# A change to a kernel

A Trainium2 kernel in raw Bass. Each change is traced through the code before it is run; then its result is given, and at the end why.

## The inputs

From the reference program:

~~~python
D_MODEL = 1024
BATCH = 1
SEQ = 1024
DEPTH = 2
DEC_BATCH = 1
DEC_SEQ = 32
PAST_LEN = 512
CHUNK = 64
N_MIXERS = 2
N_ATT = (DEPTH + N_MIXERS - 1) // N_MIXERS
N_REC = DEPTH // N_MIXERS
EPS = 1e-6
N_HEADS = 8
ATT_WIDTH = D_MODEL
HEAD_DIM = ATT_WIDTH // N_HEADS
N_KV_HEADS = 2
GROUP = N_HEADS // N_KV_HEADS
KV_WIDTH = N_KV_HEADS * HEAD_DIM
IDX_HEADS = 8
IDX_DIM = 128
MAX_SELECT = 256
QBLK = 128
ROPE_THETA = 10000.0
ATT_SCALE = HEAD_DIM ** -0.5
IDX_SCALE = (IDX_HEADS * IDX_DIM) ** -0.5
ATT_IN = 2 * ATT_WIDTH + 2 * KV_WIDTH + IDX_HEADS * IDX_DIM + IDX_DIM + IDX_HEADS
REC_HEADS = 8
REC_DK = 128
REC_DV = D_MODEL // REC_HEADS
REC_KW = REC_HEADS * REC_DK
REC_WIDTH = REC_HEADS * REC_DV
REC_IN = 2 * REC_KW + 2 * REC_WIDTH
kernel_name = 'dsa_hgrn2_streaming_step'
_drawn_inputs = setup_inputs
def setup_inputs(seed: int = 0) -> dict:
    key = jax.random.key(seed)
    ks = jax.random.split(key, 14)
    nrm = lambda kk, shape, scale: jax.random.normal(kk, shape, jnp.float32) * scale
    return {
        'x_prompt': nrm(ks[0], (BATCH, SEQ, D_MODEL), 1.0),
        'x_sample': nrm(ks[1], (DEC_BATCH, DEC_SEQ, D_MODEL), 1.0),
        'cache_k': nrm(ks[2], (N_ATT, DEC_BATCH, PAST_LEN, N_KV_HEADS, HEAD_DIM), 1.0),
        'cache_v': nrm(ks[3], (N_ATT, DEC_BATCH, PAST_LEN, N_KV_HEADS, HEAD_DIM), 1.0),
        'cache_kidx': nrm(ks[4], (N_ATT, DEC_BATCH, PAST_LEN, IDX_DIM), 1.0),
        'state_rec': nrm(ks[5], (N_REC, DEC_BATCH, REC_HEADS, REC_DK, REC_DV), 0.3),
        'norm_w': 1.0 + nrm(ks[6], (DEPTH, D_MODEL), 0.02),
        'final_norm_w': 1.0 + nrm(ks[7], (D_MODEL,), 0.02),
        'att_w_in': nrm(ks[8], (N_ATT, D_MODEL, ATT_IN), D_MODEL ** -0.5),
        'att_w_out': nrm(ks[9], (N_ATT, ATT_WIDTH, D_MODEL), ATT_WIDTH ** -0.5),
        'rec_w_in': nrm(ks[10], (N_REC, D_MODEL, REC_IN), D_MODEL ** -0.5),
        'rec_w_out': nrm(ks[11], (N_REC, REC_WIDTH, D_MODEL), REC_WIDTH ** -0.5),
        'rec_gnorm_w': 1.0 + nrm(ks[12], (N_REC, REC_HEADS, REC_DV), 0.02),
        'rec_lb_logits': nrm(ks[13], (N_REC, REC_KW), 0.5),
    }
def setup_inputs(seed=0):
    import zlib
    import numpy as np
    out = dict(_drawn_inputs(seed))
    spreads = {}
    factors = {'state_rec': 7.621, 'final_norm_w': 2.863, 'rec_gnorm_w': 5.538}
    for name, (base, spread) in spreads.items():
        noise = np.random.default_rng([zlib.crc32(name.encode()), seed]).standard_normal(out[name].shape)
        drawn = base * np.exp(spread * noise) if base else spread * noise
        out[name] = __import__('jax').numpy.asarray(drawn.astype(out[name].dtype))
    for name, factor in factors.items():
        out[name] = (out[name] * factor).astype(out[name].dtype)
    return out
~~~

## The kernel

This version passes the check below. Parts that the changes do not touch are left out, as marked.

~~~python
from contextlib import ExitStack
import numpy as np
import concourse.bass as bass
from concourse import mybir
ALU = mybir.AluOpType
ACT = mybir.ActivationFunctionType
AX = mybir.AxisListType
F32 = mybir.dt.float32
F32R = mybir.dt.float32r
BF16 = mybir.dt.bfloat16
U32 = mybir.dt.uint32
U8 = mybir.dt.uint8
P = 128
# ... lines 14 to 16 left out
T = SEQ + DEC
NT = (T + P - 1) // P
SAMPLE = NT - 1
CW = T // 3
EPS = 1e-6
HEADS, KVH, GROUP, HD = 8, 2, 4, 128
# ... lines 23 to 32 left out
W_SLOTS = 3
TILES = [KI0] + [QI0 + P * i for i in range(IH)] + [K0 + P * i for i in range(KVH)]
for _i in range(HEADS):
    TILES += [Q0 + P * _i, Z0 + P * _i]
RH, DK, DV = 8, 128, 128
REC_Q, REC_F, REC_V, REC_Z = range(4)
REC_TILES = [(_part, _head) for _head in range(RH) for _part in (REC_F, REC_Q, REC_V, REC_Z)]
REC_SLOTS = 3
LEVELS = 6
G_FLOOR = 1.0e-19
def rows(t):
    return DEC if t == SAMPLE else P
def span(t):
    return slice(t * P, t * P + rows(t))
def keys(t):
    return KEYS_S if t == SAMPLE else P * (t + 1)
class Space:
    def __init__(self, nc, start):
        self.nc, self.at = nc, start
    def __call__(self, name, shape, dt=F32):
        t = self.nc.alloc_sbuf_tensor_at(name, shape, dt, offset=self.at)
        size = (2 if dt == BF16 else 4) * int(np.prod(shape[1:]))
        self.at += (size + 31) // 32 * 32
        return t
BIG = KT * T * 4
def build(nc, io):
    with ExitStack() as ctx:
        def sem(name):
            return ctx.enter_context(nc.semaphore(name))
        ps = [ctx.enter_context(nc.psum_tensor(f"bank{i}", [P, 512], F32)) for i in range(4)]
        wide = ctx.enter_context(nc.psum_tensor("wide", [P, 4, 512], F32))
        space = Space(nc, (nc.sbuf_base + 31) // 32 * 32)
        ident = space("ident", [P, P])
        columns = space("columns", [P, 4, KT])
        half = space("minus_half", [P, 1])
# ... lines 68 to 70 left out
        S = dict(io=io, sem=sem, ps=ps, wide=wide, ident=ident, columns=columns, half=half, stats=stats,
                 lo_at=lo_at, third_at=third_at, rest_at=rest_at)
        S["hn_hi"] = Space(nc, hi_at)("hn_hi", [P, KT, T], F32R)
        S["hn_lo"] = Space(nc, lo_at)("hn_lo", [P, KT, T], F32R)
        S["gT"] = Space(nc, third_at)("qiT_zT_gT", [P, KT, T])
        S["pT"] = Space(nc, hi_at)("pT", [P, 2, 8, GROUP, P])
        S["wf_raw"] = Space(nc, hi_at)("wf_raw", [P, KT, D])
        S["wf_lo"] = Space(nc, hi_at)("wf_lo", [P, KT, D], F32R)
        S["wf_hi"] = Space(nc, lo_at)("wf_hi", [P, KT, D], F32R)
        S["rw_raw"] = Space(nc, third_at)("rw_raw", [P, REC_SLOTS, KT, P])
        S["rw_lo"] = Space(nc, third_at)("rw_lo", [P, REC_SLOTS, KT, P], F32R)
        S["rw_hi"] = Space(nc, third_at + REC_SLOTS * KT * P * 4)("rw_hi", [P, REC_SLOTS, KT, P], F32R)
        S["rec_raw_in"] = [sem(f"rec_raw_in{i}") for i in range(REC_SLOTS)]
        S["rec_hi_done"], S["rec_lo_done"] = sem("rw_hi"), sem("rw_lo")
        S["q_dram"] = nc.dram_tensor("q_rotated", (HEADS, HD, T), F32, kind="Internal").ap()
        S["h_dram"] = nc.dram_tensor("residual", (T, D), F32, kind="Internal").ap()
        S["g_dram"] = nc.dram_tensor("gated", (RH, DV, T), F32, kind="Internal").ap()
        space = Space(nc, rest_at)
        S["kT"] = space("kT", [P, KVH, T])
        S["kiT"] = space("kiT", [P, T])
        S["v"] = space("v", [P, NT, KVH * HD])
        S["kTs"] = space("kT_sample", [P, KVH, KEYS_S])
        S["cv"] = space("cache_v", [P, PAST // P, KVH * HD])
        S["score"] = space("score", [P, sum(keys(t) for t in range(2, NT))])
        S["open"] = space("open_mask", [P, 3 * P])
        v_at = space.at - (3 * P + sum(keys(t) for t in range(2, NT)) - PAST // P * 384) * 4
        S["wv_raw"] = Space(nc, v_at)("wv_raw", [P, KT, VW])
        S["wv_lo"] = Space(nc, v_at)("wv_lo", [P, KT, VW], F32R)
        w_at = space.at
# ... lines 100 to 106 stand in the diff
        S["wo_raw"] = Space(nc, w_at)("wo_raw", [P, KT, D])
        S["wo_lo"] = Space(nc, w_at)("wo_lo", [P, KT, D], F32R)
        assert w_at + KT * D * 4 <= space.at
        ni = NT - 2
        S["counts"] = space("counts", [P, 2 * ni])
        S["limits"] = space("limits", [P, 3, ni])
        S["sel"] = space("select_state", [P, 5, ni])
        S["bits"] = space("bits", [P, 3, ni], U32)
        S["marks"] = space("marks", [P, 2, D], BF16)
        S["ranks"] = space("ranks", [P, D])
        S["wo_hi0_at"] = space.at
        S["wo_hi"] = [Space(nc, at)(f"wo_hi{n}", [P, KT, 512], F32R) for n, at in enumerate((space.at, rest_at))]
        S["wo_hi_done"], S["wo_lo_done"] = sem("wo_hi"), sem("wo_lo")
        S["raw_in"] = [sem(f"raw_in{i}") for i in range(W_SLOTS)]
        S["w_hi_done"], S["w_lo_done"] = sem("w_hi"), sem("w_lo")
        S["tables_in"], S["cache_in"] = sem("tables_in"), sem("cache_in")
        project_and_attend(nc, S, space)
        out_recur_final(nc, S)
def split_normed(dve, S, layer, bank, g, t, tr_ready, count, hi_done, lo_done, act_hi_done=None):
    r = rows(t)
# ... lines 127 to 129 left out
    hi = S["hn_hi"][:, 4 * g:4 * g + 4, span(t)]
# ... lines 131 to 136 left out
    for k in range(4):
        last = dve.scalar_tensor_tensor(S["hn_lo"][:, 4 * g + k, span(t)], x[:, k], w[:, k:k + 1],
# ... lines 139 to 144 left out
        last = pe.matmul(out, l, r, start=n == 0, stop=n == len(passes) - 1)
# ... lines 146 to 149 left out
def out_weights_lo(engine, S, c):
    (ks, cols), n = weight_pieces()[c], c // 2
    engine.wait_ge(S["wo_hi_done"], c + 1)
    engine.tensor_tensor(S["wo_lo"][:, ks, cols], S["wo_raw"][:, ks, cols], S["wo_hi"][n][:, ks, :].bitcast(F32),
# ... lines 154 to 163 left out
def token_block(t):
    return (slice(T - P, T), slice(P - DEC, P)) if t == SAMPLE else (span(t), slice(0, P))
def weight_pieces():
    return [(slice(4 * g, 4 * g + 4), slice(512 * n, 512 * (n + 1))) for n in range(2) for g in range(2)]
def output_product(pe, S, g_parts, w_parts, t, n, u):
    if t == SAMPLE:
# ... lines 170 to 173 left out
        return last
    return product(pe, S["ps"][u % 4][:], [lambda k, x=x: x[:, t % 2, k, :] for x in g_parts],
                   [lambda k, x=x: x[n][:, k, :] for x in w_parts])
def norm_stats_pool(pool, stats, half, t, squares_ready, count, pool_order, rstd_ready):
    r = rows(t)
    pool.wait_ge(squares_ready, count)
    pool.tensor_scalar(stats[0:r, 1, t:t + 1], stats[0:r, 0, t:t + 1], 1.0 / D, EPS, ALU.mult,
                       ALU.add).then_inc(pool_order, 1)
    pool.wait_ge(pool_order, t + 1)
    pool.tensor_tensor(stats[0:r, 2, t:t + 1], stats[0:r, 1, t:t + 1], half[0:r, :],
                       ALU.pow).then_inc(rstd_ready, 1)
def token_rows(io, t):
    if t == SAMPLE:
        return io["x_sample"][0]
    return io["x_prompt"][0, span(t), :]
def cached_keys(score):
    return score[:, 0:PAST // P * 384].rearrange("p (b c) -> p b c", b=PAST // P)
def project_and_attend(nc, S, space):
    swapped = space("swapped", [P, 3, CW])
    relu = space("relu", [P, 2, 512])
# ... lines 194 to 199 stand in the diff
        @block.sync
        def _(sp):
            for stage in stages:
                stage["sync"](sp)
        @block.tensor
        def _(pe):
            for stage in stages:
                stage["tensor"](pe)
        @block.scalar
        def _(act):
            for stage in stages:
                stage["scalar"](act)
        @block.gpsimd
        def _(pool):
            for stage in stages:
                stage["gpsimd"](pool)
        @block.vector
        def _(dve):
            for stage in stages:
                stage["vector"](dve)
def input_norm(nc, S):
    io, sem, ps, wide = S["io"], S["sem"], S["ps"], S["wide"]
    stats, half, ident, columns = S["stats"], S["half"], S["ident"], S["columns"]
# ... lines 223 to 231 left out
    space = Space(nc, S["third_at"])
# ... lines 233 to 267 left out
    def scalar(act):
        def upper(t):
            for g in range(2):
                act.wait_ge(tr_ready, 2 * t + g + 1)
                act.copy(S["hn_hi"][:, 4 * g:4 * g + 4, span(t)], transposed(t, g)).then_inc(hi_done, 1)
# ... lines 273 to 298 left out
    def gpsimd(pool):
        pool.memset(half[:], -0.5).then_inc(half_ready, 1)
        pool.wait_ge(half_ready, 1)
        for t in range(NT):
            norm_stats_pool(pool, stats, half, t, squares_ready, t + 1, mean_ready, rstd_ready)
            if 0 <= t - FIRST_WEIGHT - 2 < W_SLOTS:
                split_weights_lo(pool, S, t - FIRST_WEIGHT - 2)
    def vector(dve):
# ... lines 307 to 315 left out
        for t in range(NT):
            if t + 1 < NT:
                scale(t + 1)
            for g in range(2):
                dve.wait_ge(hi_done, 2 * t + g + 1)
                at = slice(4 * g, 4 * g + 4)
                dve.tensor_tensor(S["hn_lo"][:, at, span(t)], transposed(t, g),
                                  S["hn_hi"][:, at, span(t)].bitcast(F32), ALU.subtract).then_inc(lo_done, 1)
# ... lines 324 to 360 left out
def attention_project(nc, S):
    io, sem, ps, wide, hn = S["io"], S["sem"], S["ps"], S["wide"], (S["hn_hi"], S["hn_lo"])
    zT, kT, kiT, v, ident, q_dram = S["gT"], S["kT"], S["kiT"], S["v"], S["ident"], S["q_dram"]
# ... lines 364 to 366 left out
    tiles, SLOTS = TILES, W_SLOTS
    itiles = list(range(2, NT))
    at, off = {}, 0
    for t in itiles:
        at[t] = off
        off += keys(t)
    units = []
    for c, col in enumerate(tiles):
        if col == K0 + P:
            for t in itiles:
                for piece in range((keys(t) + 511) // 512):
                    units += [("score", h, piece, t) for h in range(IH)]
        if Z0 <= col < QI0:
            units += [("gate", c, part, zT[:, (col - Z0) // P]) for part in range(3)]
        elif col < K0:
            units += [("q", c, part, col // P) for part in range(3)]
        else:
            target = kiT[:] if col == KI0 else qiT[:, (col - QI0) // P] if col >= QI0 else kT[:, (col - K0) // P]
            units += [("rope", c, part, target) for part in range(3)]
    N = len(units)
    dves = [u[0] == "rope" for u in units]
    n_act = list(range(N + 1))
    n_dve = [sum(dves[:i]) for i in range(N + 1)]
    n_rope = [sum(u[0] in ("rope", "q") for u in units[:i]) for i in range(N + 1)]
    n_q = [sum(u[0] == "q" for u in units[:i]) for i in range(N + 1)]
    n_score = [sum(u[0] == "score" for u in units[:i]) for i in range(N + 1)]
    first_score = next(i for i, u in enumerate(units) if u[0] == "score")
    last_of_tile = {u[1]: i for i, u in enumerate(units) if u[0] != "score"}
# ... lines 395 to 400 stand in the diff
    for i, u in enumerate(units):
        if i > rope_last:
            time += 3850
            counted_after[i] = min(BITS, time // PACE)
    first_gate = min(i for i, u in enumerate(units) if u[0] == "gate")
    rows_before = {first_gate + 3 + 3 * t: t for t in range(NT)}
    def rotated(i):
        kind, c, part, target = units[i]
        return relu[:, n_q[i] % 2, 0:CW] if kind == "q" else target[:, part * CW:(part + 1) * CW]
    const_in, cache_in, raw_in = S["tables_in"], S["cache_in"], S["raw_in"]
    cache_tr, cache_out = sem("cache_tr"), sem("cache_out")
    lo_done, v_read = S["w_lo_done"], S["v_read"]
    q_stored = [sem("q_stored0"), sem("q_stored1")]
    acc_ready = sem("acc_ready")
    act_read, dve_read = sem("act_read"), sem("dve_read")
    sin_done, cos_done, rope_done, ki_s_done = sem("sin_done"), sem("cos_done"), sem("rope_done"), sem("ki_s_done")
    scored, order = sem("scored"), sem("select_order")
    proposed, act_counted = sem("proposed"), sem("act_counted")
    k_tr, k_out, stored, open_done = sem("k_tr"), sem("k_out"), [sem("stored0"), sem("stored1")], sem("open_done")
    v_stored = sem("v_stored")
# ... lines 421 to 430 left out
    if True:
        def sync(sp):
            def load(c):
                if c >= SLOTS:
                    sp.wait_ge(acc_ready, last_of_tile[c - SLOTS] + 1)
                sp.dma_start(raw[:, c % SLOTS], w_in[:, :, tiles[c]:tiles[c] + P]).then_inc(raw_in[c % SLOTS], 16)
            def store_q(c, parts):
                for i, (kind, tile, part, head) in enumerate(units):
                    if kind == "q" and tile == c and part in parts:
                        sp.wait_ge(rope_done, n_rope[i + 1])
                        sp.dma_start(q_dram[head, :, part * CW:(part + 1) * CW],
                                     relu[:, n_q[i] % 2, 0:CW]).then_inc(q_stored[n_q[i] % 2], 16)
            def store_rows(t):
                sp.wait_ge(k_out, t + 1)
                src = k_rows[0:rows(t), t % 2, :]
                if t == SAMPLE:
                    k_dst, ki_dst = io["k_sample"][0, 0], io["kidx_sample"][0, 0]
                else:
                    k_dst, ki_dst = io["k_prompt"][0, 0, span(t)], io["kidx_prompt"][0, 0, span(t)]
                sp.dma_start(k_dst.rearrange("t h d -> t (h d)"), src[:, 0:256]).then_inc(stored[t % 2], 16)
                sp.dma_start(ki_dst, src[:, 256:384]).then_inc(stored[t % 2], 16)
            done = 0
            for c in range(SLOTS, len(tiles) + SLOTS):
                store_q(c - SLOTS, (0,))
                if c < len(tiles):
                    load(c)
                store_q(c - SLOTS, (1, 2))
                if c == SLOTS:
                    sp.wait_ge(v_read, NT)
                    sp.dma_start(io["v_prompt"][0, 0].rearrange("(t p) h d -> p t (h d)", p=P), v[:, 0:SAMPLE, :]).then_inc(v_stored, 16)
                    sp.dma_start(io["v_sample"][0, 0].rearrange("t h d -> t (h d)"), v[0:DEC, SAMPLE, :]).then_inc(v_stored, 16)
                for i in range(done, last_of_tile[c - SLOTS] + 1):
# ... lines 463 to 470 stand in the diff
        S["rows_stored"], S["v_stored"], S["open_done"], S["cache_out"] = rows_stored, v_stored, open_done, cache_out
        S["units_read"], S["ropes_read"], S["k_rows_out"] = (act_read, n_act[N]), (dve_read, n_dve[N]), k_out
        def tensor(pe):
            def transpose_cache():
                pe.wait_ge(cache_in, 48)
                pe.wait_ge(v_read, NT)
                pe.wait_ge(S["columns_out"], 1)
                for j in range(3):
                    for b in range(PAST // P):
                        last = pe.transpose(wide[:, j, b * P:b * P + P], ck[:, b, j * P:j * P + P], ident[:])
                    last.then_inc(cache_tr, 1)
            def transpose_rows(t):
                pe.wait_ge(rope_done, n_rope[first_gate])
                if t >= 2:
                    pe.wait_ge(k_out, t - 1)
                for j in range(3):
                    src = kiT[:, span(t)] if j == 2 else kT[:, j, span(t)]
                    last = pe.transpose(wide[0:rows(t), t % 2, j * P:(j + 1) * P], src, ident[:])
                last.then_inc(k_tr, 1)
            pe.wait_ge(S["hn_lo0_done"], 2 * NT)
            seen = -1
            for i, (kind, c, part, target) in enumerate(units):
# ... lines 493 to 505 left out
                if kind in ("rope", "q", "gate"):
                    last = product(pe, bank[:, 0:CW], [lambda k, x=x: x[:, c % SLOTS, k, :] for x in w],
                                   [lambda k, x=x: x[:, k, part * CW:(part + 1) * CW] for x in hn])
                else:
# ... lines 510 to 515 left out
                    src = kiTs if t == SAMPLE else kiT
                    last = pe.matmul(bank[0:rows(t), 0:size], qiT[:, c, span(t)],
                                     src[:, part * size:(part + 1) * size], start=True, stop=True)
                last.then_inc(acc_ready, 1)
        def scalar(act):
# ... lines 521 to 530 left out
            def count_signs(step):
                act.wait_ge(proposed, step + 1)
                for i in SIGNED:
                    t = itiles[i]
                    act.activation(signs[0:rows(t), 0:keys(t)], score[0:rows(t), at[t]:at[t] + keys(t)], ACT.Sign,
                                   bias=bits[0:rows(t), (step + 1) % 2, i:i + 1].bitcast(F32), scale=-1.0,
                                   accum_out=counts[0:rows(t), i:i + 1]).then_inc(act_counted, 1)
                    act.wait_ge(act_counted, len(SIGNED) * step + SIGNED.index(i) + 1)
            counted = 0
            for i, (kind, c, part, target) in enumerate(units):
# ... lines 541 to 545 left out
                if kind in ("rope", "q"):
# ... lines 547 to 551 left out
                    if kind == "q":
                        if n_q[i] >= 2:
                            act.wait_ge(q_stored[n_q[i] % 2], 16 * (n_q[i] // 2))
                        last = act.copy(rotated(i), ps[i % 4][:, 0:CW])
                    last.then_inc(act_read, 1)
                elif kind == "gate":
# ... lines 558 to 613 left out
        def vector(dve):
            n_order = 0
            def step(instruction):
                nonlocal n_order
                n_order += 1
                instruction.then_inc(order, 1)
            def link(instruction):
                step(instruction)
# ... lines 622 to 624 left out
            def close(t):
                if t != SAMPLE:
                    step(dve.memset(score[0:BLK, at[t] + keys(t) - BLK:at[t] + keys(t)], FAR))
            def flat(j):
                return sel[:, j, :]
            def begin():
                link(dve.memset(counts[:, NI:2 * NI], 0.0))
                link(dve.memset(counts[:, 0:NI], 2.0 * KEYS_S * P))
                step(dve.memset(sel[:], 0.0))
# ... lines 634 to 640 left out
            def turn():
                link(dve.tensor_tensor(flat(0), counts[:, NI:2 * NI], limits[:, 0, :], ALU.is_ge))
                step(dve.tensor_scalar(flat(1), flat(0), 2.0, -1.0, ALU.mult, ALU.add))
                link(dve.tensor_tensor(flat(2), flat(0), limits[:, 2, :], ALU.mult))
                link(dve.tensor_tensor(flat(2), flat(2), limits[:, 1, :], ALU.add))
                for i, t in enumerate(itiles):
                    step(dve.tensor_scalar(sel[:, 3, i:i + 1], flat(2)[:, i:i + 1], -2.0 if i in SIGNED else -1.0,
                                           keys(t) + 1.0, ALU.mult, ALU.add))
                for i, t in enumerate(itiles):
                    r = rows(t)
                    step(dve.tensor_scalar(tile(i, t), tile(i, t), sel[0:r, 1, i:i + 1], None, ALU.mult))
# ... lines 652 to 655 left out
            def count(i, t, bound, op, first):
                r = rows(t)
                dve.wait_ge(order, n_order - (i > 0))
                step(dve.tensor_scalar(marks[0:r, i % 2, 0:keys(t)], tile(i, t), bound, 0.0, op, ALU.add,
                                       accum_out=counts[0:r, first + i:first + i + 1]))
# ... lines 661 to 675 left out
            def next_float():
# ... lines 677 to 686 left out
                for i in range(NI):
                    if i not in SIGNED:
                        step(dve.memset(bits[:, 2, i:i + 1], 0))
# ... lines 690 to 694 left out
            for i, (kind, c, part, target) in enumerate(units):
# ... lines 696 to 700 left out
                elif kind == "score":
                    s, r, n, h = n_score[i], rows(target), keys(target), c
                    size = n if n <= 512 else n // 2
                    dst = score[0:r, at[target] + part * size:at[target] + (part + 1) * size]
                    if s == 0:
                        dve.wait_ge(v_read, NT)
                        dve.wait_ge(cache_tr, 3)
                    dve.wait_ge(act_read, n_act[i + 1])
                    if h == 0:
                        dve.tensor_scalar(dst, relu[0:r, s % 2, 0:size], wi[0:r, target, h:h + 1], None,
                                          ALU.mult).then_inc(scored, 1)
                    else:
                        dve.wait_ge(scored, s)
                        dve.scalar_tensor_tensor(dst, relu[0:r, s % 2, 0:size], wi[0:r, target, h:h + 1], dst,
                                                 ALU.mult, ALU.add).then_inc(scored, 1)
                if kind != "score" and n_score[i] == n_score[N]:
                    if not begun:
                        begun = True
                        dve.wait_ge(scored, n_score[i])
                    if kind == "rope" and work:
                        work.pop(0)()
            for n in range(BITS):
# ... lines 723 to 733 stand in the diff
        masks[t] = score[0:rows(t), off:off + keys(t)]
        off += keys(t)
    def banks(i):
        n = (keys(items[i][0]) + P - 1) // P
        return [(a, min(4, n - a)) for a in range(0, n, 4)]
    first_bank = [sum(len(banks(j)) for j in range(i)) for i in range(N + 1)]
    def key_rows(t, j):
        return DEC if t == SAMPLE and j == PAST // P else P
    keys_done = sem("sample_keys_done")
    logits_ready, logits_read, exp_done = sem("logits_ready"), sem("logits_read"), sem("exp_done")
    probs_ready, pT_ready, pT_out = sem("probs_ready"), sem("pT_ready"), sem("pT_out")
# ... lines 745 to 778 stand in the diff
        def gpsimd(pool):
            def divide(i):
                t, h = items[i]
                r, n = rows(t), keys(t)
                pool.wait_ge(inv_done, i + 1)
                pool.tensor_scalar(probs[0:r, i % RING, 0:n], probs[0:r, i % RING, 0:n], low[0:r, 2, i:i + 1], None,
                                   ALU.mult).then_inc(probs_ready, 1)
            pool.tensor_copy(kTs[:, :, PAST:], kT[:, :, SEQ:T]).then_inc(keys_done, 1)
            for i in range(N):
                divide(i)
        def tensor(pe):
            def multiply(i):
                t, h = items[i]
                n = keys(t)
                if t == SAMPLE:
# ... lines 794 to 805 stand in the diff
                t, h = items[i]
                r = rows(t)
                pe.wait_ge(probs_ready, i + 1)
                for u, (a, n) in enumerate(banks(i), first_bank[i]):
                    if u >= 2:
                        pe.wait_ge(pT_out, u - 1)
                    for j in range(a, a + n):
                        kr = key_rows(t, j)
                        last = pe.transpose(ps[u % 2][0:kr, (j - a) * P:(j - a) * P + r],
                                            probs[0:r, i % RING, j * P:j * P + kr], ident[0:r, 0:r])
                    last.then_inc(pT_ready, 1)
            def mix(g, quarter):
                t, h = items[4 * g]
                kv, r = h // GROUP, rows(t)
                if quarter == 0:
                    pe.wait_ge(pT_out, first_bank[4 * g + 4])
                    if g >= 2:
                        pe.wait_ge(gated, g - 1)
                n = (keys(t) + P - 1) // P
                for j in range((n * quarter + 3) // 4, (n * (quarter + 1) + 3) // 4):
                    kr = key_rows(t, j)
                    src = cv[:, j] if t == SAMPLE and j < PAST // P else v[0:kr, SAMPLE if t == SAMPLE else j]
# ... lines 828 to 844 left out
        def vector(dve):
# ... lines 846 to 851 left out
            def marking(t):
                i, r, n, x = t - 2, rows(t), keys(t), masks[t]
                sign, bound, left = (sel[0:r, j, i:i + 1] for j in (1, 3, 4))
                above, on, rank = marks[0:r, 0, 0:n], marks[0:r, 1, 0:n], ranks[0:r, 0:n]
                def start():
                    link(dve.tensor_tensor(bound, bits[0:r, 1, i:i + 1].bitcast(F32), sign, ALU.mult))
                    link(dve.tensor_scalar(x, x, sign, None, ALU.mult))
                    if t != SAMPLE:
                        link(dve.memset(x[0:BLK, n - BLK:n], FAR))
                return [
                    start,
                    lambda: link(dve.tensor_scalar(above, x, bound, 0.0, ALU.is_gt, ALU.add,
                                                   accum_out=counts[0:r, i:i + 1])),
                    lambda: link(dve.tensor_scalar(on, x, bound, None, ALU.is_equal)),
                    lambda: link(dve.tensor_tensor(left, limits[0:r, 0, i:i + 1], counts[0:r, i:i + 1], ALU.subtract)),
                    lambda: link(dve.tensor_tensor_scan(rank, on, on, 0.0, ALU.add, ALU.max)),
                    lambda: link(dve.scalar_tensor_tensor(rank, rank, left, on, ALU.is_le, ALU.mult)),
                    lambda: link(dve.scalar_tensor_tensor(rank, rank, 1.0, above, ALU.subtract, ALU.add)),
                    lambda: link(dve.tensor_scalar(x, rank, OFF, None, ALU.mult)),
                ]
            def shift(i):
                t, h = items[i]
                r, n = rows(t), keys(t)
                dve.wait_ge(logits_ready, i + 1)
                if i >= RING:
                    dve.wait_ge(pT_ready, first_bank[i - RING + 1])
                dve.tensor_tensor_reduce(out=probs[0:r, i % RING, 0:n], in0=logits[0:r, i % 2, 0:n],
                                         in1=masks[t], scale=-ATT_SCALE, scalar=3.0e38, op0=ALU.add,
                                         op1=ALU.min, accum_out=low[0:r, 0, i:i + 1]).then_inc(logits_read, 1)
            def gate(g):
                t, h = items[4 * g]
                dve.wait_ge(mixed, g + 1)
                dve.tensor_tensor(gT[:, h:h + 4, span(t)],
# ... lines 885 to 899 stand in the diff
                    dve.wait_ge(exp_done, i - 1)
                    dve.reciprocal(low[0:rows(t), 2, i - 2:i - 1], low[0:rows(t), 1, i - 2:i - 1]).then_inc(inv_done, 1)
                if i in (6 * HEADS + 4, 7 * HEADS + 4):
                    out_weights_lo(dve, S, i // HEADS - 6)
                if i >= 12 and i % 4 == 0:
                    gate((i - 12) // 4)
        def scalar(act):
            for i in range(N + LAG):
                if i < N:
                    t, h = items[i]
                    r, n = rows(t), keys(t)
                    act.wait_ge(logits_read, i + 1)
                    act.activation(probs[0:r, i % RING, 0:n], probs[0:r, i % RING, 0:n], ACT.Exp, scale=-1.0,
                                   bias=low[0:r, 0, i:i + 1], accum_out=low[0:r, 1, i:i + 1]).then_inc(exp_done, 1)
                if i >= LAG:
                    t, h = items[i - LAG]
                    g = (i - LAG) // 4
                    if g >= 2 and h % 4 == 0:
                        act.wait_ge(mixed, g - 1)
                    for u, (a, m) in enumerate(banks(i - LAG), first_bank[i - LAG]):
# ... lines 920 to 924 left out
                if i in (6 * HEADS, 7 * HEADS):
                    act.wait_ge(wo_in, 64)
                    out_weights_hi(act, S, i // HEADS - 6)
# ... lines 928 to 951 left out
def attention_out(nc, S):
    io, sem, ps, wide = S["io"], S["sem"], S["ps"], S["wide"]
    stats, half, gT, ident = S["stats"], S["half"], S["gT"], S["ident"]
# ... lines 955 to 960 left out
    space = Space(nc, S["rest_at"])
    w_hi, w_lo = S["wo_hi"], [S["wo_lo"][:, :, n * 512:(n + 1) * 512] for n in range(2)]
    space.at = S["wo_at"] + KT * D * 4
    h = space("h_rows", [P, 2, D])
    assert space.at <= S["wo_hi0_at"]
    below = Space(nc, S["rest_at"] + KT * 512 * 4)
# ... lines 967 to 973 left out
    if True:
        def sync(sp):
            for t in range(NT):
# ... lines 977 to 979 left out
                if t >= 1:
                    sp.wait_ge(h_ready, 2 * t)
                    sp.dma_start(S["h_dram"][span(t - 1), :], h[0:rows(t - 1), (t - 1) % 2, :]).then_inc(stored[(t - 1) % 2], 16)
# ... lines 983 to 986 left out
            sp.dma_start(S["h_dram"][span(SAMPLE), :], h[0:DEC, SAMPLE % 2, :]).then_inc(stored[SAMPLE % 2], 16)
# ... lines 988 to 1009 left out
        def vector(dve):
# ... lines 1011 to 1013 left out
            def split_lo(t):
                dve.wait_ge(g_hi_done, t + 1)
                low = g_hi[:, t % 2, :, DEC:2 * DEC] if t == SAMPLE else g_lo[:, t % 2]
                dve.tensor_tensor(low, gT[:, :, span(t)], g_hi[:, t % 2, :, 0:rows(t)].bitcast(F32),
# ... lines 1018 to 1021 left out
            for t in range(NT):
# ... lines 1023 to 1029 left out
                for n in range(2):
                    of, product_rows = slice(n * 512, (n + 1) * 512), ps[(2 * t + n) % 4][0:r, :]
                    dve.wait_ge(out_ready, 2 * t + n + 1)
                    if t == SAMPLE:
# ... lines 1034 to 1047 left out
        def scalar(act):
            def split_hi(t):
                if t >= 2:
                    act.wait_ge(out_ready, 2 * (t - 1))
                act.copy(g_hi[:, t % 2, :, 0:rows(t)], gT[:, :, span(t)]).then_inc(g_hi_done, 1)
# ... lines 1053 to 1072 left out
        def gpsimd(pool):
            for t in range(NT):
                if t == SAMPLE:
                    for c in range(REC_SLOTS):
                        rec_weights_lo(pool, S, c)
                norm_stats_pool(pool, stats, half, t, squares_ready, t + 1, mean_ready, rstd_ready)
    S["turn_sample"], S["hn_lo1"], S["out_read"], S["sample_read"] = lambda pe: turn(pe, SAMPLE), lo_done, h_ready, shifted
# ... lines 1080 to 1093 left out
def recurrence(nc, S):
    io, sem, ps, wide, hn = S["io"], S["sem"], S["ps"], S["wide"], (S["hn_hi"], S["hn_lo"])
    g_dram, ident, columns, half = S["g_dram"], S["ident"], S["columns"], S["half"]
    SLOTS = REC_SLOTS
    PER_HEAD = 12
    products, at = [], {}
    def plan(kind, head, g, level=None):
        at[kind, head, g, level] = len(products)
# ... lines 1102 to 1106 left out
    for p in range(RH):
# ... lines 1108 to 1116 left out
        for level in [LEVELS] + list(range(LEVELS)):
            for g in pair_groups(level):
                plan("pairs", p, g, level)
# ... lines 1120 to 1128 left out
    def group(g):
        return (slice(SEQ, T), slice(SAMPLE, NT), DEC) if g == 2 else (
# ... lines 1131 to 1148 left out
    space = Space(nc, S["third_at"])
    space.at += 2 * SLOTS * KT * P * 4
# ... lines 1151 to 1167 left out
    states = space("states", [P, SAMPLE - 1, DV])
    pairs = space("pairs", [P, NT, P])
# ... lines 1170 to 1173 left out
    masks = Space(nc, space.at)("level_masks", [P, LEVELS, P], U8)
# ... lines 1175 to 1181 left out
    f_hi = [Space(nc, at)(f"f_hi{x}", [P, KT, P], F32R) for x, at in enumerate(f_at)]
    f_lo = [Space(nc, at + KT * P * 4)(f"f_lo{x}", [P, KT, P], F32R) for x, at in enumerate(f_at)]
    EARLY = RH - 1
    def f_count(t, late):
        return t + 3 if t >= 2 else 3 + t if late else t + 1
    def f_heads(t, late):
        return slice(0, RH) if t >= 2 else slice(EARLY, RH) if late else slice(0, EARLY)
    def final_hi(act, t, late):
# ... lines 1190 to 1194 left out
        act.copy(f_hi[t % 2][:, of, 0:rows(t)], S["gT"][:, of, span(t)]).then_inc(f_hi_done, 1)
    def final_lo(dve, t, late):
        of = f_heads(t, late)
        dve.wait_ge(f_hi_done, f_count(t, late))
        low = f_hi[t % 2][:, of, DEC:2 * DEC] if t == SAMPLE else f_lo[t % 2][:, of]
        dve.tensor_tensor(low, S["gT"][:, of, span(t)], f_hi[t % 2][:, of, 0:rows(t)].bitcast(F32),
                          ALU.subtract).then_inc(f_lo_done, 1)
    def final_product(pe, t, n, heads):
# ... lines 1203 to 1206 left out
        kinds = ((f_hi, 0), (f_hi, 1)) if t == SAMPLE else ((f_hi, 0), (f_lo, 0), (f_hi, 1))
# ... lines 1208 to 1212 left out
    S.update(final_hi=final_hi, final_lo=final_lo, final_product=final_product, final_ready=final_ready, EARLY=EARLY,
# ... lines 1214 to 1217 left out
    def wait_h_stored(engine):
        engine.wait_ge(S["h_stored"][0], 16 * ((NT + 1) // 2))
        engine.wait_ge(S["h_stored"][1], 16 * (NT // 2))
    S["wait_h_stored"] = wait_h_stored
    def final_weights_lo(engine, c, wf_lo_done):
        ks, cols = weight_pieces()[c]
        engine.wait_ge(wf_hi_done, c + 1)
        engine.tensor_tensor(S["wf_lo"][:, ks, cols], S["wf_raw"][:, ks, cols],
                             S["wf_hi"][:, ks, cols].bitcast(F32), ALU.subtract).then_inc(wf_lo_done, 1)
    if True:
        def sync(sp):
            def load(c):
                if c >= SLOTS:
                    sp.wait_ge(acc_ready, 3 * (c - SLOTS + 1))
                sp.dma_start(raw[:, c % SLOTS], rec_weights(io, c)).then_inc(raw_in[c % SLOTS], 16)
# ... lines 1233 to 1235 left out
            for c in range(SLOTS, len(REC_TILES)):
# ... lines 1237 to 1240 left out
            def load_gated(t):
                sp.dma_start(S["gT"][:, 0:STORED, span(t)],
                             g_dram[0:STORED, :, span(t)].rearrange("h p t -> p h t")).then_inc(g_in[t], 16)
# ... lines 1244 to 1253 left out
        def tensor(pe):
            def project(i):
# ... lines 1256 to 1258 left out
                elif i >= 2:
                    pe.wait_ge(S["out_read"], 2 * SAMPLE - 3 + i)
                else:
                    pe.wait_ge(S["out_read"], 2 * SAMPLE + i + 1)
# ... lines 1263 to 1266 left out
                last = product(pe, ps[i % 4][:, 0:CW], [lambda n, x=x: x[:, c % SLOTS, n, :] for x in w],
                               [lambda n, x=x: x[:, n, part * CW:(part + 1) * CW] for x in hn])
                last.then_inc(acc_ready, 1)
            def multiply(kind, head, g, level=None):
# ... lines 1271 to 1276 left out
                tokens, cs, r = group(g)
                slot = head % 2
                for j, c in enumerate(range(cs.start, cs.stop)):
# ... lines 1280 to 1285 left out
                    elif kind == "v_T":
# ... lines 1287 to 1289 left out
                    elif kind == "state":
# ... lines 1291 to 1294 left out
                    elif kind == "pairs":
# ... lines 1296 to 1301 left out
                    elif kind == "out":
# ... lines 1303 to 1305 left out
                        if j == 0:
                            pe.wait_ge(dve_read, n_dve[at["pairs", head, g, LEVELS - 1] + 1])
                        last = pe.matmul(out, pairs[0:r, c, 0:r], v[0:r, slot, c, :], start=True, stop=c == 0)
# ... lines 1309 to 1320 left out
            for p in range(RH):
# ... lines 1322 to 1341 left out
                for level in [LEVELS] + list(range(LEVELS)):
                    for g in pair_groups(level):
                        multiply("pairs", p, g, level)
# ... lines 1345 to 1347 left out
            for t in range(2):
                final_product(pe, t, 0, slice(0, EARLY))
            for g in range(3):
                multiply("out_T", RH - 1, g)
        def scalar(act):
# ... lines 1353 to 1359 left out
            def read_product(kind, head, g, dst):
                i = at[kind, head, g, None]
                tokens, cs, r = group(g)
# ... lines 1363 to 1368 left out
            def forget_gate(head):
                if head >= 2:
                    act.wait_ge(product_ready, at["pairs", head - 2, 1, LEVELS] + 1)
# ... lines 1372 to 1385 left out
            def split(c):
                if SLOTS <= c < len(REC_TILES):
# ... lines 1388 to 1393 left out
            split(SLOTS)
            for p in range(RH):
# ... lines 1396 to 1400 left out
                split(4 * p + 1 + SLOTS)
# ... lines 1402 to 1409 left out
                split(4 * p + 2 + SLOTS)
# ... lines 1411 to 1419 left out
                split(4 * p + 3 + SLOTS)
                if p + 1 < RH:
                    forget_gate(p + 1)
                    split(4 * p + 4 + SLOTS)
# ... lines 1424 to 1437 left out
        def gpsimd(pool):
            def split(c):
                if SLOTS <= c < len(REC_TILES):
# ... lines 1441 to 1448 left out
            split(SLOTS)
            for head in range(RH):
# ... lines 1451 to 1455 left out
                split(4 * head + 1 + SLOTS)
# ... lines 1457 to 1459 left out
                for level in range(LEVELS):
                    if level == 3:
                        split(4 * head + 2 + SLOTS)
# ... lines 1463 to 1472 left out
                split(4 * head + 3 + SLOTS)
                if 1 <= head <= STORED:
                    store_gated(head - 1)
                if head + 1 < RH:
                    keep(head + 1)
                    split(4 * head + 4 + SLOTS)
# ... lines 1479 to 1481 left out
                for c in range(2):
                    cs, r = ((slice(0, SAMPLE), P), (slice(SAMPLE, NT), DEC))[c]
# ... lines 1484 to 1488 left out
                pool.tensor_tensor(sums[:, 2, :], sums[:, 1, :], half[:].to_broadcast([P, NT]),
# ... lines 1490 to 1496 left out
        def vector(dve):
# ... lines 1498 to 1515 left out
            def gate_out(head):
                if head >= STORED:
                    dve.wait_ge(acc_ready, RH * PER_HEAD)
                for g in range(3):
                    i = at["out_T", head, g, None]
                    tokens, cs, r = group(g)
# ... lines 1522 to 1527 left out
            def differences(head):
# ... lines 1529 to 1535 left out
                dve.tensor_tensor(kb[:, 0:SEQ].rearrange("p (c x) -> p c x", x=P),
                                  bc[:, :, P - 1:P].to_broadcast([P, SAMPLE, P]), bc, ALU.subtract)
# ... lines 1538 to 1552 left out
            def scale_queries(head):
                slot = head % 2
                dve.wait_ge(exp_done, 9 * head + 1)
                link(dve.tensor_copy(decay_end[:, 0:SAMPLE], qb[:, P - 1:SEQ:P]))
                link(dve.tensor_copy(decay_end[:, SAMPLE:NT], qb[:, T - 1:T]))
# ... lines 1558 to 1573 left out
            def carry(head):
# ... lines 1575 to 1579 left out
                for g in range(3):
                    i = at["state", head, g, None]
                    dve.wait_ge(product_ready, i + 1)
                    tokens, cs, r = group(g)
                    for j, c in enumerate(range(cs.start, cs.stop)):
# ... lines 1585 to 1591 left out
                        else:
                            old = states[:, c - 1, :]
                            new = last_state[:, slot, 0, :] if c == SAMPLE - 1 else states[:, c, :]
# ... lines 1595 to 1600 left out
            def select_pairs(head):
                for g in range(3):
                    i = at["pairs", head, g, LEVELS]
                    tokens, cs, r = group(g)
# ... lines 1605 to 1607 left out
                    dve.tensor_tensor(pairs[0:r, cs, 0:r], part, twos[0:r, 0:r].unsqueeze(1).to_broadcast([r, n, r]),
                                      ALU.mult).then_inc(dve_read, 1)
                before = {g: at["pairs", head, g, LEVELS] for g in range(3)}
                for level in range(LEVELS):
                    for g in pair_groups(level):
                        i = at["pairs", head, g, level]
                        m = P >> (level + 1)
                        tokens, cs, r = group(g)
                        n, blocks = cs.stop - cs.start, r // (2 * m)
                        dst = seconds(pairs[0:r, cs, 0:r], level)[:, :, :, 1, :]
# ... lines 1618 to 1624 left out
            sets = ((slice(0, SAMPLE), P), (slice(SAMPLE, NT), DEC))
# ... lines 1626 to 1656 left out
def final_out(nc, S):
    io, sem, ps = S["io"], S["sem"], S["ps"]
    stats, half = S["stats"], S["half"]
# ... lines 1660 to 1663 left out
    space = Space(nc, S["levels_at"])
# ... lines 1665 to 1669 left out
    def sync(sp):
# ... lines 1671 to 1673 left out
        for t in range(NT):
# ... lines 1675 to 1677 left out
            sp.dma_start(h[0:rows(t), t % 2, :], S["h_dram"][span(t), :]).then_inc(h_in[t % 2], 16)
# ... lines 1679 to 1682 left out
        sp.dma_start(y_rows(io, SAMPLE), y[0:DEC, SAMPLE % 2, :]).then_inc(stored[SAMPLE % 2], 16)
        sp.wait_ge(stored[0], 16 * ((NT + 1) // 2))
        sp.wait_ge(stored[1], 16 * (NT // 2))
    def tensor(pe):
        for t in range(NT):
            for n in range(2):
# ... lines 1689 to 1691 left out
                final_product(pe, t, n, slice(S["EARLY"] if t < 2 and n == 0 else 0, RH)).then_inc(out_ready, 1)
    def vector(dve):
        for t in range(NT):
# ... lines 1695 to 1698 left out
            for n in range(2):
# ... lines 1700 to 1702 left out
                if t == SAMPLE:
# ... lines 1704 to 1716 left out
    def scalar(act):
        for t in range(NT):
# ... lines 1719 to 1721 left out
            if t == SAMPLE:
# ... lines 1723 to 1731 left out
    def gpsimd(pool):
        for t in range(NT):
            norm_stats_pool(pool, stats, half, t, squares_ready, t + 1, mean_ready, rstd_ready)
    return dict(sync=sync, tensor=tensor, scalar=scalar, gpsimd=gpsimd, vector=vector)
def y_rows(io, t):
    return io["y_sample"][0] if t == SAMPLE else io["y_prompt"][0, span(t), :]
# ... lines 1738 to 1744 left out
def shape_constants():
# ... lines 1746 to 1750 left out
    for i, t in enumerate(range(2, NT)):
        for p in range(P):
            n = KEYS_S if t == SAMPLE else BLK * ((t * P + p) // BLK + 1)
            k = SEL_SAMPLE if t == SAMPLE else SEL_PROMPT
# ... lines 1755 to 1763 left out
def kernel(**inputs):
# ... lines 1765 to 1770 left out
    for name, a in given.items():
# ... lines 1772 to 1778 left out
~~~

## The check

Each version is built for the chip and then run in the instruction-level simulator with its race detector on. The run must end, and the outputs must be finite and agree with the reference within bounds. A version can fail by a data race, a semaphore race, a deadlock, NaN or inf, wrong values, a read of memory that it has not written, or a refusal by the build. The simulator fills memory that was never written with NaN and refuses most reads of bytes that still belong to an earlier tile.

## Change 1, to the kernel above

~~~diff
--- before.py
+++ after.py
@@ -100,7 +100,7 @@
         S["w_raw"] = space("w_raw", [P, W_SLOTS, KT, P])
         S["w_lo"] = Space(nc, w_at)("w_lo", [P, W_SLOTS, KT, P], F32R)
         S["w_hi"] = space("w_hi", [P, W_SLOTS, KT, P], F32R)
-        S["q_first"] = Space(nc, space.at)("q_first", [P, 2, HEADS, P])
+        S["q_first"] = [None, None] + [Space(nc, space.at + j * GROUP * P * 4)(f"q_first{2 + j}", [P, GROUP, P]) for j in range(2)]
         S["cos"] = space("cos", [P, T])
         S["sin"] = space("sin", [P, T])
         S["wo_at"] = w_at
@@ -194,6 +194,7 @@
     S["wi"] = space("wi", [P, NT, IH])
     S["kiTs"] = space("kiT_sample", [P, KEYS_S])
     S["signs"] = space("signs", [P, D], BF16)
+    S["q_first"][0:2] = [space(f"q_first{j}", [P, GROUP, P]) for j in range(2)]
     S["swapped"], S["relu"] = swapped, relu
     stages = [input_norm(nc, S), attention_project(nc, S), attention(nc, S)]
     with nc.Block() as block:
@@ -395,6 +396,7 @@
     after = {}
     for c in range(SLOTS, len(tiles)):
         after.setdefault(min(last_of_tile[c - SLOTS] + 2, last_of_tile[c - 1]), []).append(c)
+    EARLY = HEADS - 2
     BITS, PACE = 31, 5000
     rope_last = max(i for i, u in enumerate(units) if u[0] == "rope")
     counted_after, time = {}, 0
@@ -463,8 +465,16 @@
                     if i in rows_before:
                         store_rows(rows_before[i])
                 done = last_of_tile[c - SLOTS] + 1
+                if tiles[c - SLOTS] == EARLY * P:
+                    first = 3 * (EARLY + 1)
+                    sp.wait_ge(q_stored[0], 16 * ((first + 1) // 2))
+                    sp.wait_ge(q_stored[1], 16 * (first // 2))
+                    for group in range(2):
+                        load_queries(sp, S, group)
             for stored_q in q_stored:
                 sp.wait_ge(stored_q, 16 * n_q[N] // 2)
+            for group in range(2, 4):
+                load_queries(sp, S, group)
         def rows_stored(engine):
             engine.wait_ge(stored[0], 32 * ((NT + 1) // 2))
             engine.wait_ge(stored[1], 32 * (NT // 2))
@@ -723,11 +733,20 @@
                 search(n)
             next_float()
     return dict(sync=sync, tensor=tensor, scalar=scalar, gpsimd=gpsimd, vector=vector)
+def query_groups():
+    pairs = [(t, half) for small in range(NT // 2) for half in range(2) for t in (small, SAMPLE - 1 - small)]
+    return pairs + [(SAMPLE, 0), (SAMPLE, 1)]
+def load_queries(sp, S, group):
+    t, half = query_groups()[group]
+    sp.dma_start(S["queries"](group)[:, :, 0:rows(t)],
+                 S["q_dram"][GROUP * half:GROUP * (half + 1), :, span(t)].rearrange("h p t -> p h t")).then_inc(
+                     S["q_in"][group % 4], 16)
 def attention(nc, S):
     sem, ps, wide, pT, q_dram = S["sem"], S["ps"], S["wide"], S["pT"], S["q_dram"]
     gT, kT, v, ident = S["gT"], S["kT"], S["v"], S["ident"]
     kTs, cv, score, opened = S["kTs"], S["cv"], S["score"], S["open"]
-    items = [(t, h) for t in range(NT) for h in range(HEADS)]
+    groups = query_groups()
+    items = [(t, GROUP * half + h) for t, half in groups for h in range(GROUP)]
     N, LAG, RING = len(items), 4, 5
     masks, off = {0: opened[:, 0:P], 1: opened[:, P:3 * P]}, 0
     for t in range(2, NT):
@@ -745,34 +764,29 @@
     mixed, gated, order, inv_done = sem("mixed"), sem("gated"), sem("mark_order"), sem("inv_done")
     counts, limits, sel, bits, marks, ranks = (S[n] for n in ("counts", "limits", "sel", "bits", "marks", "ranks"))
     logits = wide[:].rearrange("p (s b) c -> p s (b c)", s=2)
-    q_in, wo_in = [sem("q_in0"), sem("q_in1")], sem("wo_in")
+    q_in, wo_in = [sem(f"q_in{j}") for j in range(4)], sem("wo_in")
+    S["q_in"] = q_in
     w_out = S["io"]["att_w_out"][0].rearrange("(k p) c -> p k c", p=P)
     space = Space(nc, S["lo_at"])
     probs = space("probs", [P, RING, SEQ])
     low = space("low", [P, 3, N])
-    q_next = space("q_tile", [P, 2, HEADS, P])
-    q_in_first = [sem("q_in_first0"), sem("q_in_first1")]
-    def queries(t):
-        return (S["q_first"] if t < 2 else q_next)[:, t % 2]
-    def wait_queries(engine, t):
-        if t < 2:
-            engine.wait_ge(q_in_first[t], 16)
-        else:
-            engine.wait_ge(q_in[t % 2], 16 * (t // 2))
+    q_next = space("q_tile", [P, 4, GROUP, P])
+    marked = [SAMPLE - 2] + [t for pair in range(2, NT // 2) for t in (SAMPLE - 1 - pair, pair)] + [SAMPLE]
+    def queries(group):
+        return S["q_first"][group] if group < 4 else q_next[:, group % 4]
+    S["queries"] = queries
     if True:
         def sync(sp):
-            for t in range(NT):
-                if t == 2:
+            for group in range(4, len(groups)):
+                if group == 4:
                     sp.wait_ge(logits_ready, 1)
-                elif t >= 4:
-                    sp.wait_ge(logits_ready, HEADS * (t - 1))
-                sp.dma_start(queries(t)[:, :, 0:rows(t)],
-                             q_dram[:, :, span(t)].rearrange("h p t -> p h t")).then_inc(
-                                 q_in_first[t] if t < 2 else q_in[t % 2], 16)
-                if t == 3:
-                    sp.wait_ge(logits_ready, 2 * HEADS)
+                if group == 8:
+                    sp.wait_ge(logits_ready, 4 * GROUP)
                     for ks, cols in weight_pieces():
                         sp.dma_start(S["wo_raw"][:, ks, cols], w_out[:, ks, cols]).then_inc(wo_in, 16)
+                if group >= 8:
+                    sp.wait_ge(logits_ready, GROUP * (group - 3))
+                load_queries(sp, S, group)
             S["rows_stored"](sp)
             sp.wait_ge(S["v_stored"], 32)
             sp.wait_ge(wo_in, 64)
@@ -794,12 +808,13 @@
                     pe.wait_ge(keys_done, 1)
                 if i >= 2:
                     pe.wait_ge(logits_read, i - 1)
-                if h == 0:
-                    wait_queries(pe, t)
+                group = i // GROUP
+                if i % GROUP == 0:
+                    pe.wait_ge(q_in[group % 4], 16 * (group // 4 + 1))
                 src = kTs if t == SAMPLE else kT
                 for a in range(0, n, 512):
                     e = min(n, a + 512)
-                    last = pe.matmul(logits[0:rows(t), i % 2, a:e], queries(t)[:, h, 0:rows(t)],
+                    last = pe.matmul(logits[0:rows(t), i % 2, a:e], queries(group)[:, i % GROUP, 0:rows(t)],
                                      src[:, h // GROUP, a:e], start=True, stop=True)
                 last.then_inc(logits_ready, 1)
             def transpose(i):
@@ -885,15 +900,15 @@
                                   ps[2 + g % 2][:, 0:4 * rows(t)].rearrange("p (g q) -> p g q", g=4),
                                   gT[:, h:h + 4, span(t)], ALU.mult).then_inc(gated, 1)
             dve.wait_ge(S["open_done"], 3)
+            S["rows_stored"](dve)
+            for step in marking(SAMPLE - 1):
+                step()
             dve.wait_ge(*S["units_read"])
-            S["rows_stored"](dve)
+            steps = [step for t in marked for step in marking(t)]
             for i in range(N + 12):
                 if i < N:
-                    t, h = items[i]
-                    if h == 0 and 2 <= t + 1 < NT:
-                        steps = marking(t + 1)
                     shift(i)
-                    if 2 <= t + 1 < NT:
+                    if steps:
                         steps.pop(0)()
                 if 2 <= i <= N + 1:
                     t, h = items[i - 2]
~~~

### Trace

1. The diff, hunk by hunk.
 - `q_first` becomes four tiles `[P, GROUP, P]` of 2048 B. Entries 2 and 3 lie over the start of `cos`. Entries 0 and 1 are new space after `signs`.
 - `EARLY = HEADS - 2` is added in `attention_project`.
 - Sync loads groups 0 and 1 after head 6's stores, and groups 2 and 3 after all q stores.
 - `query_groups` and `load_queries` are added, and `items` is reordered by half tile.
 - `q_in` becomes four semaphores and `q_in_first` goes. `q_tile` becomes `[P, 4, GROUP, P]`, and the attention sync loop runs over groups 4 to 17.
 - PE waits `q_in[group % 4]` and reads `queries(group)`.
 - DVE marks tile 7 first, then pops one marking step per item.

2. Group order. NT = 9 and SAMPLE = 8. The pairs are (0,0),(7,0),(0,1),(7,1),(1,0),(6,0),(1,1),(6,1),(2,0),(5,0),(2,1),(5,1),(3,0),(4,0),(3,1),(4,1), then (8,0),(8,1). That is 18 groups and 72 items, as before. `items[4*g]` has h = 0 or 4, so `gate` and `mix` still cover one tile and one kv half.

3. Are masks ready in time? Tile 7 is first used at item 4 and is marked before the loop. `marked` is [6, 5, 2, 4, 3, 8], with eight steps each.
 - Tile 6 takes i = 0..7 and is used at item 20.
 - Tile 5 takes 8..15 (item 36), and tile 2 takes 16..23 (item 32).
 - Tile 4 takes 24..31 (item 52), and tile 3 takes 32..39 (item 48).
 - Tile 8 takes 40..47 (item 64).
 Every mask finishes ahead of its use on the same engine. The body of `link` in this stage is left out.

4. New SBUF. From `wo_hi0_at`: swapped 4224, relu 4096, wi 288, kiTs 2176, signs 2048, which is 12832. The new tiles occupy 12832..14880 and 14880..16928. `wo_hi[0]` covers 0..16384, so the top grows by 544 B.
 The rest region up to `wo_hi0_at` is 8448+4224+9216+4352+4096+19072+1536+24576+8448+416+8192 = 92576. With 16928, three BIG of 33792 (101376), and 672 for ident, columns and half, the sum is 211552, plus stats of about 128 B. The Trainium skill's SBUF page leaves about 208 KiB, 212992 B. It appears to fit; `sbuf_base` and lines 68 to 70 are not printed.

5. Does `wo_hi[0]` overwrite queries 0 and 1 too soon? ACT writes it at i = 48 and 56, after `act.wait_ge(logits_read, i + 1)`, at least 49. Items 0..7 were multiplied before their shift, so their reads are over.

6. Do `q_first[2]` and `[3]` hit live tables? They cover bytes 0..4096 of `cos`. Their loads follow waits for all 24 q stores (192 on each `q_stored`), which follow `rope_done` for every q unit. Rope reads are finished. `wo_raw` spans w_at..w_at+32768 and `cos` starts at w_at+24576, so it covers them. Its load waits `logits_ready` for 16, which is groups 0..3. Closed.

7. Early loads of groups 0 and 1. Both take heads 0..3. After head 6, 21 stores are issued: 11 on `q_stored[0]` and 10 on `q_stored[1]`, and the waits are for 176 and 160. All issued increments are required, so `q_dram` is written for those heads. Those stores depend only on `rope_done` already waited for, so SP does not block on itself.

8. Slot reuse in `q_tile`. `lo_at` holds probs 20480, low 864 and q_tile 8192, below 33792. Groups 4..7 write slots 0..3 for the first time after `logits_ready` 1, when PE has finished the reads of `hn_lo`. Group 8 waits 20, so group 4 has been read. Group 17 waits 56, so group 13 has been read. The data reuse is ordered.

9. Semaphore reuse. Group g increments `q_in[g % 4]` by 16, and PE waits `16 * (group // 4 + 1)`. Can group 4+j's increments arrive while group j is still in flight? Groups 4..7 are issued by SP with one guard only:
 `if group == 4: sp.wait_ge(logits_ready, 1)`.
 For j = 0: item 0 multiplies only after `q_in[0]` is 16, so group 0 has landed before group 4 starts. Clean.
 For j = 1: group 5 is issued after item 0. PE reaches the wait for `q_in[1]` only at item 4. Nothing printed makes SP wait for group 1's completion.

10. For j = 2 and 3 it is sharper. Groups 2 and 3 are the last DMAs of the projection's sync. The next SP action is the wait for `logits_ready` 1, and that value depends on group 0, which was loaded far earlier. SP may then issue groups 6 and 7 while 2 and 3 are in flight. PE's wait `q_in[2] >= 16` at item 8 can be filled partly by group 6's increments, and PE may then read part of `q_first[2]` before it has landed.

11. Does order on the SP queue save it? The Trainium skill's DMA page says that completion is not FIFO per issuing engine, and that two DMAs in flight sharing one semaphore can pass a wait before the earlier one has landed. Queue order therefore does not close it. The removed code kept `q_in_first` apart from `q_in`. There, t = 3 was also issued after `logits_ready` 1, but with its own semaphore, so t = 1's wait could not be met by it. The change merges the two.

12. Do later groups share the fault? Group 8 waits for `logits_ready` 20, past PE's wait for group 4, and each later group does likewise. The fault is confined to `q_in[1]`, `q_in[2]` and `q_in[3]` between the first and second round.

13. Moved waits on DVE. `rows_stored` still precedes marking, and `units_read` still precedes the first `shift`, which writes `probs`. Marking tile 7 uses score, marks, counts and sel, which the selection on the same engine used last. The hidden aliases of `k_rows` are covered by `rows_stored`.

14. Weighing. Masks, slots, space and deadlock all appear to close. The one open place is the shared `q_in` semaphores, where a wait for 16 can be met by either of two unordered DMAs. A detector should object to the wait that mixed increments can satisfy. The unordered read of `q_first` is its consequence. The forecast is a semaphore race.

Verdict before the run: it fails with a semaphore race (chance of passing: 13 in 100).

### Result

The version failed with a semaphore race.

~~~text
SemaphoreRace: PE (I-3163) waits for semaphore $170 q_in2 >= 16, which can be met by SP (I-277) (incremented it to 16) and also by SP (I-282) (incremented it to 32): on hardware the wait may pass after either.
~~~

## Trying a fix

Steps 9 to 11 already found this fault. `q_in2` reaches 16 from group 2 and 32 from group 6, and PE waits for 16. Groups 5 and 7 repeat the slip on `q_in1` and `q_in3`. SP needs the earlier group's full count before it issues the next.

~~~diff
--- before.py
+++ after.py
@@ -787,4 +787,6 @@
                 if group >= 8:
                     sp.wait_ge(logits_ready, GROUP * (group - 3))
+                else:
+                    sp.wait_ge(q_in[group % 4], 16)
                 load_queries(sp, S, group)
             S["rows_stored"](sp)
~~~

Groups 4 to 7 now each start after all 16 increments of the earlier group on their semaphore, so PE's wait for 16 can be met only by that earlier group. Groups 8 to 17 keep their `logits_ready` waits. The needed loads are already issued, so no deadlock arises, and no semaphore or space is added. The remaining risk is a second fault behind the first, in left-out aliases or at the moved marking, which seems small. Chance of passing: 86 in 100.

The patched version passed the check.

The run confirms that the patched order satisfies the check; it does not show how a chip behaves, since the patched version was not run on one. The patch cures the fault. It gives up the overlap of groups 6 and 7 with groups 2 and 3. For group 4 the new wait repeats what `logits_ready` 1 already proves. The text before the patch counts group 5 on `q_in1` among the slips, which goes too far. Head 7's three q stores follow group 1 on the SP queue. They and the load each cover 128 partitions, so they run on all 16 engines. An engine's semaphore increment lands only after that engine's earlier writes, and SP waits for these stores in full before it issues group 5. Group 1's increments have therefore landed by then. Keeping the first four groups off the later groups' semaphores should be another mend.

## Why change 1 failed

The deciding rule is that an increment which a wait did not count, but which could also meet it, must be ordered after that wait, or after the increments that the wait counted. Groups 6 and 7 had neither order behind `logits_ready` 1. Before the change, `q_in_first` kept the first loads on semaphores of their own.

A chip could be harmed (not run). The Trainium skill's DMA page says that two DMAs in flight on one semaphore can pass a wait before the first has landed, so PE could read part of `q_first[2]` stale.

The trace in hindsight. The forecast was right, and by the cause reported. Steps 10 and 11 decided it, and they hold. The message confirms step 10's `q_in[2]`. It names one wait, so `q_in[3]` rests on the code, and no run tested it alone. Step 9 is wrong for j = 1, and so is step 12 where it counts `q_in[1]` among the faulty semaphores: the waits for head 7's q stores, which were issued after group 1, already order group 1's increments before group 5. That rests on the code too, since the message does not speak of `q_in[1]`.

Step 13 rests partly on left-out lines: `count_signs` on ACT also reads `score` and writes `counts`, and the waits that close this are not all printed. Step 4's total rests on the unseen `sbuf_base` and stats. The patched version keeps these buffers and passed, so neither doubt stopped the check.

To carry over. When separate semaphores for the first loads are merged into a ring, check for each slot that the second DMA's increments are ordered after all of the first's, or after the consumer's wait for the first; a guard that proves an earlier group landed does not cover the groups issued after it.
